# A change to a kernel

A Trainium2 kernel in raw Bass. Each change is traced through the code before it is run; then its result is given, and at the end why.

## The inputs

From the reference program:

~~~python
D_MODEL = 1024
BATCH = 1
SEQ = 512
DEPTH = 2
SSM_WIDTH = D_MODEL // 2
SSM_GROUP = 16
SSM_GROUPS = SSM_WIDTH // SSM_GROUP
SSM_STATE = 64
POOL_WIDTH = D_MODEL // 2
POOL_WINDOWS = (2, 4, 8, 16)
POOL_GROUP = POOL_WIDTH // len(POOL_WINDOWS)
HEAD_DIM = 64
N_HEADS = (D_MODEL // 2) // HEAD_DIM
N_KV_HEADS = 2
GQA_GROUP = N_HEADS // N_KV_HEADS
ATTN_WIDTH = N_HEADS * HEAD_DIM
KV_WIDTH = N_KV_HEADS * HEAD_DIM
BRANCH_WIDTH = D_MODEL // 2
N_BRANCH = 3
CMP_BLOCK = 32
CMP_STRIDE = 16
CMP_HIDDEN = 256
SEL_BLOCK = 64
SEL_TOP = 16
WINDOW = 512
Q_BLOCK = 64
ROPE_THETA = 10000.0
FF_HIDDEN = -(-8 * D_MODEL // (3 * 256)) * 256
DEEPNORM_ALPHA = (2 * DEPTH) ** 0.25
DEEPNORM_BETA = (8 * DEPTH) ** -0.25
LN_EPS = 1e-5
NEG = -1e30
IN_SIZES = (SSM_WIDTH, POOL_WIDTH, ATTN_WIDTH) + (KV_WIDTH,) * 6 + (3 * N_HEADS, N_BRANCH * D_MODEL)
IN_WIDTH = sum(IN_SIZES)
IN_OFFSETS = tuple(sum(IN_SIZES[:i + 1]) for i in range(len(IN_SIZES) - 1))
~~~

The reference program's inputs, by name, type and shape:

~~~text
x: float32 [1, 512, 1024]
positions: int32 [1, 512]
w_in: float32 [2, 1024, 5400]
ssm_a_re: float32 [2, 32, 64]
ssm_a_im: float32 [2, 32, 64]
ssm_log_dt: float32 [2, 32]
ssm_b_re: float32 [2, 32, 64, 16]
ssm_b_im: float32 [2, 32, 64, 16]
ssm_c_re: float32 [2, 32, 16, 64]
ssm_c_im: float32 [2, 32, 16, 64]
ssm_d: float32 [2, 512]
ssm_w_glu: float32 [2, 512, 1024]
pool_w: float32 [2, 4, 128, 128]
pool_scale: float32 [2, 512]
cmp_pos: float32 [2, 2, 32, 64]
cmp_w1: float32 [2, 2, 2048, 256]
cmp_b1: float32 [2, 2, 256]
cmp_w2: float32 [2, 2, 256, 64]
w_branch: float32 [2, 3, 512, 1024]
w_out: float32 [2, 1024, 1024]
ln_g: float32 [2, 2, 1024]
ln_b: float32 [2, 2, 1024]
ffn_w_in: float32 [2, 1024, 5632]
ffn_w_out: float32 [2, 2816, 1024]
~~~

## The kernel

This version passes the check below. Parts that the changes do not touch are left out, as marked.

~~~python
import math
from contextlib import ExitStack
import numpy as np
import concourse.bass as bass
from concourse import mybir
D, S, L, P = 1024, 512, 2, 128
KD = D // P
FF = 2816
KF = FF // P
HD, CH, NCMP, CSTR = 64, 256, 31, 16
NP = 32
SG, SC, SN = 32, 16, 64
TAP, NCH = 8, S // 8
# ... lines 14 to 24 left out
NA1, NA2, NB1, NB2, NGL, NC, NO, NF, NG = 6, 4, 2, 4, 4, 10, KD, 2 * KF, KF
OA1 = 0
OA2 = OA1 + NA1
# ... lines 28 to 35 stand in the diff
OG = OF + NF
NSLAB = OG + NG
ACT_OUTS = OGL
# ... lines 39 to 54 left out
def build_program(nc, wstream, w1s, smalls, norms, consts, xin, pos, out):
# ... lines 56 to 60 left out
    ADD, SUB, MUL, MAX, MIN = ALU.add, ALU.subtract, ALU.mult, ALU.max, ALU.min
# ... lines 62 to 66 left out
    def place(name, at, shape, dt=f32):
        n = 1
        for d in shape[1:]:
            n *= d
        used[name] = (at, at + n)
        return nc.alloc_sbuf_tensor_at(name, shape, dt, offset=base + 4 * at)
# ... lines 73 to 83 left out
    xh = own("xh", [P, KD, S], f32r)
    xl = own("xl", [P, KD, S], f32r)
# ... lines 86 to 102 left out
    ys_at = top[0]
# ... lines 104 to 108 left out
    sin_t = own("sin_t", [P, S])
# ... lines 110 to 124 left out
    at = big_at + 8192 + 10 * S
# ... lines 126 to 139 left out
    ta = more("ta", [P, 576])
    tb = more("tb", [P, 576])
# ... lines 142 to 145 left out
    at = big_at + 4096
# ... lines 147 to 151 left out
    at = xf_at
# ... lines 153 to 157 left out
    at = big_at + 8192
# ... lines 159 to 169 left out
    kam = place("kam", ys_at, [SC, 8, P])
    skip = place("skip", ys_at + 1024, [SC, SG, SC])
    at = ys_at
    zpm = more("zpm", [P, 2, 2, S // 2])
# ... lines 174 to 179 stand in the diff
    rt1 = place("rt1", big_at + 20480 + 512, [P, S])
    rt2 = place("rt2", big_at + 20480 + 1024, [P, S])
    at = big_at + 12288
# ... lines 183 to 188 left out
    qraw_a = place("qraw_a", big_at + 11776, [P, S])
# ... lines 190 to 213 left out
    with ctx:
        ps = ctx.enter_context(nc.psum_tensor("ps", [P, 8, S], f32))
        def sem(name):
            return ctx.enter_context(nc.semaphore(name))
        raw_loaded = [sem("raw_loaded_even"), sem("raw_loaded_odd")]
        hi_ready, lo_ready, slab_done = sem("hi_ready"), sem("lo_ready"), sem("slab_done")
        act_out_freed, dve_out_freed = sem("act_out_freed"), sem("dve_out_freed")
        x_in = [sem("x_in_%d" % g) for g in range(4)]
        x_hi, x_ready = sem("x_hi"), sem("x_ready")
        consts_in, small_in = sem("consts_in"), sem("small_in")
        w1_in = [sem("w1_keys_in"), sem("w1_values_in")]
        rope_arg, rope_done = sem("rope_arg"), sem("rope_done")
        toep_zero = sem("toep_zero")
        qgate_psum, qgate_copied, qgate_tok, qgate_tanh = (sem(n) for n in ("qgate_psum", "qgate_copied", "qgate_tok", "qgate_tanh"))
        k_shifted, krot_done = [sem("k_rope_shifted"), sem("k_cmp_shifted")], sem("krot_done")
        vtok_psum, vtok_ready = sem("vtok_psum"), sem("vtok_ready")
        z_perm, z_ready = sem("z_perm"), sem("z_ready")
        z2_in = [sem("z2_keys_in"), sem("z2_values_in")]
        hid_tok, hid_copied, hid_psum, hid_biased, hid_ready = (
            sem(n) for n in ("hid_tok", "hid_copied", "hid_psum", "hid_biased", "hid_ready"))
        kc_psum, kc_ready = sem("kc_psum"), sem("kc_ready")
        masks_ready = sem("masks_ready")
        gelu_arg, gelu_tanh = sem("gelu_arg"), sem("gelu_tanh")
# ... lines 237 to 244 stand in the diff
        x_state_psum, x_state_taken, h_ready, y_psum, y8_ready, yt_psum, yfm_in = (sem(n) for n in ("x_state_psum", "x_state_taken", "h_ready", "y_psum", "y8_ready", "yt_psum", "yfm_in"))
        ygelu_ready, ys_hi, ys_ready = sem("ygelu_ready"), sem("ys_hi"), sem("ys_ready")
        qrot_psum, q_shifted, q_ready = sem("qrot_psum"), sem("q_shifted"), sem("q_ready")
        cs_psum, cs_taken, cs_shift, cs_exp, cs_ready, cs_tpsum, cs_tready = (
            sem(n) for n in ("cs_psum", "cs_taken", "cs_shift", "cs_exp", "cs_ready", "cs_tpsum", "cs_tready"))
        s_psum, s_max, s_exp, s_ratio, p_first, p_second, s_tpsum, pt_first, pt_second, o_psum, o_hi, o_ready = (
            sem(n) for n in ("s_psum", "s_max", "s_exp", "s_ratio", "p_first", "p_second", "s_tpsum", "pt_first", "pt_second", "o_psum", "o_hi", "o_ready"))
        pool_ready, mix_psum, mix_hi_ready, mix_ready = sem("pool_ready"), sem("mix_psum"), sem("mix_hi_ready"), sem("mix_ready")
        glu_tanh, glu_raw, glu_hi, glu_ready = sem("glu_tanh"), sem("glu_raw"), sem("glu_hi"), sem("glu_ready")
        mg_tanh, mg_raw, mg_hi, mg_ready = sem("mg_tanh"), sem("mg_raw"), sem("mg_hi"), sem("mg_ready")
        t_psum, ln_var, ln_sd, ln_scalars, ln_first, ln_second, xt_psum, ln_x = (
            sem(n) for n in ("t_psum", "ln_var", "ln_sd", "ln_scalars", "ln_first", "ln_second", "xt_psum", "ln_x"))
        ff_tanh, ff_raw, ff_hi, ff_ready = sem("ff_tanh"), sem("ff_raw"), sem("ff_hi"), sem("ff_ready")
        x_stored, x_back = sem("x_stored"), sem("x_back")
        out_done = sem("out_done")
# ... lines 260 to 267 left out
            return buf[:, 2 * half:2 * half + 2, 2 * P * g:2 * P * g + 2 * P].rearrange("p t (m j) -> p m t j", j=P)
# ... lines 269 to 275 stand in the diff
            n = P * (i % 8 // 2 + 1)
            return (2, n * kv) if n <= S // 2 else (2 + kv, 0)
# ... lines 278 to 284 stand in the diff
            a, b = SM[name]
# ... lines 286 to 289 left out
        def cnv(name):
            a, b = CN[name]
            return cn[:, a:b]
# ... lines 293 to 305 left out
        def _(sp):
# ... lines 307 to 311 left out
            for half in range(2):
                for g in range(4):
# ... lines 314 to 317 left out
                    part = slice(2 * half, 2 * half + 2), slice(2 * P * g, 2 * P * g + 2 * P)
# ... lines 319 to 321 left out
        def _(pool):
# ... lines 323 to 334 left out
            def tt(o, a, b, op):
                return pool.tensor_tensor(o, a, b, op)
# ... lines 337 to 346 left out
            for l in range(L):
# ... lines 348 to 382 left out
                def shift_q(j):
                    slab = first_slab(j - 1)
                    wait(act_out_freed, l * ACT_OUTS + 2 + (slab + 1))
                    q, q_shift, _ = att_bufs(j)
# ... lines 387 to 397 left out
        def _(pe):
            def products(bank, slot, blocks, hi, lo, first=True, last=True):
                for i, (blk, k) in enumerate(blocks):
                    wh = whi[:, slot, blk * P:blk * P + P]
                    wl = wlo[:, slot, blk * P:blk * P + P]
                    pe.matmul(ps[:, bank, :], wh, hi[:, k, :], start=first and i == 0, stop=False)
                    pe.matmul(ps[:, bank, :], wh, lo[:, k, :], start=False, stop=False)
                    m = pe.matmul(ps[:, bank, :], wl, hi[:, k, :], start=False, stop=last and i == len(blocks) - 1)
                return m
            def x_slab(h, c, bank, freed, o):
                pe.wait_ge(lo_ready, h * 2 + (c + 3))
                pe.wait_ge(freed, o)
                products(bank, c % 2, [(k, k) for k in range(KD)], xh, xl).then_inc(slab_done, 1)
            def x_quarter(n, half, g, x_before):
                cols = slice(2 * P * half, 2 * P * half + 2 * P)
# ... lines 413 to 486 left out
            ident = cnv("ident")
            for l in range(L):
                hl_ = l * (NSLAB // 2)
                ao = l * ACT_OUTS
# ... lines 491 to 524 left out
                def s5_turn(b, j):
                    if j:
                        pe.wait_ge(vt_ready, b)
# ... lines 528 to 531 left out
                    m.then_inc(vt_psum, 1)
                def s5_kernels(b, j):
                    if j:
                        pe.wait_ge(ka_copied, b)
                    pe.wait_ge(mats_ready[j % 2], l * 2 + (j // 2 + 1))
                    for q in range(2):
                        for g in range(4):
# ... lines 539 to 545 stand in the diff
                    pe.wait_ge(u8_in[j], (l + 1) * 16)
                    if j:
                        pe.wait_ge(x_state_taken, b)
                    for q in range(2):
                        for g in range(8):
                            par, gp = g % 2, g // 2
# ... lines 552 to 554 left out
                def s5_outputs(b, j):
                    pe.wait_ge(toep_in[j % 2], (l * 2 + (j // 2 + 1)) * 16)
                    pe.wait_ge(h_ready, b + 1)
                    if j == 0:
                        pe.wait_ge(kc_ready, l + 1)
                    pe.wait_ge(y8_ready, b + 1)
                    if j:
# ... lines 562 to 579 stand in the diff
                    for t in range(4):
                        m = pe.transpose(ps[:, bank, P * t:P * t + P], y8[:, t, :, :].rearrange("p g c -> p (g c)"), ident)
                    m.then_inc(yt_psum, 1)
# ... lines 583 to 591 stand in the diff
                for i in range(2):
                    for j in range(2):
                        rows = slice(64 * j, 64 * j + 2 * NP)
                        m = pe.transpose(ps[:, 6 + j, 2 * NP * i:2 * NP * i + 2 * NP], hidt[rows, P * i:P * i + P], ident[rows, rows])
                m.then_inc(hid_psum, 1)
                s5_turn(l * 4, 0)
# ... lines 598 to 603 stand in the diff
                    for m2 in range(2):
                        pe.matmul(ps[64 * h:64 * h + 64, 6, 0:NCMP], w2[:, m2, :], hgt[:, m2, NP * h:NP * h + NCMP],
                                  start=m2 == 0, stop=m2 == 1)
                for h in range(2):
                    for m2 in range(2):
                        m = pe.matmul(ps[NP * h:NP * h + NCMP, 7, 0:HD], hgt[:, 2 + m2, NP * h:NP * h + NCMP], w2[:, 2 + m2, :],
# ... lines 610 to 632 stand in the diff
                        m = pe.matmul(ps[:, bank, 2 * NP * t:2 * NP * t + 2 * NP], q[:, P * t:P * t + P], kct[:, :], start=True, stop=True)
                    m.then_inc(cs_psum, 1)
                def compressed_turned(j):
                    pc = att_bufs(j)[2]
                    for t in range(4):
                        m = pe.transpose(ps[0:2 * NP, 3, P * t:P * t + P], pc[:, t, :, :].rearrange("p v n -> p (v n)"), ident)
# ... lines 639 to 650 left out
                def turned(i):
# ... lines 652 to 654 left out
                    for k in range(t + 1):
                        for kv in range(2):
                            bank, at = turned_at(i, kv)
                            m = pe.transpose(ps[:, bank, at + P * k:at + P * k + P], prob[:, i % 3, kv, P * k:P * k + P], ident)
                    m.then_inc(s_tpsum, 1)
                def weighted(i):
# ... lines 661 to 672 left out
                    if br and t:
                        for t2 in range(t) if t == 1 else ():
                            pe.matmul(ps[:, 7, P * t2:P * t2 + P], vct[:, :], pct[:, P * t2:P * t2 + P], start=False, stop=False)
# ... lines 676 to 703 stand in the diff
                    if g > 1:
                        pe.wait_ge(mix_ready, l * 4 + g)
# ... lines 706 to 712 stand in the diff
                    if u == 6 and j < 3:
# ... lines 714 to 716 left out
                    if u == 2:
# ... lines 718 to 726 stand in the diff
                    if i == 2:
                        pe.wait_ge(yfm_in, l * 4 + 4)
                    if u == 2:
                        compressed_turned(j)
                    weighted(i)
                four = [(k, k) for k in range(4)]
                four_up = [(4 + k, k) for k in range(4)]
                with pe.Fori(0, NGL // 2) as i:
                    h = hl_ + OGL // 2 + i
                    pe.wait_ge(ys_ready, l * 4 + 4)
                    pe.wait_ge(act_out_freed, ao + ACT_OUTS + 2)
                    for c in range(2):
# ... lines 739 to 741 left out
                        products(2 * c + 1, c, four_up, ysh, ysl).then_inc(slab_done, 1)
                pe.wait_ge(mix_ready, l * 4 + 5)
                pe.wait_ge(dve_out_freed, do + DC + 2)
                for c in range(2 * NC):
                    q, pr = c % 5, c // 5
                    first = do + DC + 8 * pr
                    bank = (0, 2, 0, 1, 2)[q]
# ... lines 749 to 760 left out
                    products(bank + 1, c % 2, four_up, hi, lo).then_inc(slab_done, 1)
# ... lines 762 to 772 left out
        def _(act):
            def split_hi(h, c):
                act.wait_ge(raw_loaded[c % 2], (h + (c // 2 + 1)) * 16)
                act.wait_ge(slab_done, h * 2 + (c + 1))
                act.activation(whi[:, c % 2, :], raw[:, c % 2, :], ACT.Copy).then_inc(hi_ready, 1)
# ... lines 778 to 790 left out
            def gained(n, half, g, rt, last):
# ... lines 792 to 794 left out
                for m in range(2):
                    at = n % 2 * 16 + 2 * g + m
                    gain, shift = nrm[:, n // 2, at:at + 1], nrm[:, n // 2, at + 8:at + 9]
                    src = ps[:, turned_bank(half, g), 2 * P * m:2 * P * m + 2 * P].rearrange("p (t j) -> p t j", j=P)
# ... lines 799 to 818 left out
            for q in range(4):
                part = slice(2 * (q // 2), 2 * (q // 2) + 2), slice(4 * P * (q % 2), 4 * P * (q % 2) + 4 * P)
# ... lines 821 to 830 left out
            for l in range(L):
                hl_ = l * (NSLAB // 2)
                ao = l * ACT_OUTS
# ... lines 834 to 869 left out
                act.activation(gqt[:, :], ps[:, 7, :], ACT.Copy).then_inc(qgate_copied, 1)
# ... lines 871 to 876 left out
                def a2_out(i):
# ... lines 878 to 881 left out
                    x.then_inc(act_out_freed, 1)
                def store_u(i):
                    act.wait_ge(act_out_freed, ao + 2 + (OA2 + i + 1))
# ... lines 885 to 890 left out
                def s5_turned(b):
                    act.wait_ge(vt_psum, b + 1)
                    act.activation(vt[:, :, :, :].rearrange("p q g n -> p (q g n)"), ps[:, 4:6, :].rearrange("p b n -> p (b n)"), ACT.Copy)\
                       .then_inc(vt_ready, 1)
                def s5_kernels(b):
                    act.wait_ge(ka_psum, b + 1)
                    for g in range(4):
# ... lines 898 to 904 stand in the diff
                    rows = scr_k[j].rearrange("c g x -> (c g) x")
                    src = bass.AP(tensor=rows.tensor, offset=rows.offset + SC, ap=[[SC, TAP], [2 * P, SC * 8], [1, P]])
                    act.dma_start(toeps[j % 2][:, :, :], src).then_inc(toep_in[j % 2], 16)
# ... lines 908 to 923 left out
                for j in range(2):
                    rows = slice(64 * j, 64 * j + 2 * NP)
                    x = act.activation(hidt[rows, :], ps[rows, 6, 0:CH], ACT.Copy)
                x.then_inc(hid_copied, 1)
                def s5_outputs(b, j):
                    act.wait_ge(y_psum, b + 1)
# ... lines 930 to 937 stand in the diff
                    act.activation(yfm[:, j, :].rearrange("p (h t n) -> p h t n", h=2, t=4),
                                   ps[:, bank, :].rearrange("p (t h n) -> p h t n", h=2, t=4), ACT.Copy).then_inc(yfm_in, 1)
                def b1_split(i):
                    split_hi(hl_ + OB1 // 2, i)
                def u_out(i, n, bank):
                    slab_out(hl_, n)
                    act.activation(upool[:, i, :], ps[:, bank, :], ACT.Copy).then_inc(act_out_freed, 1)
                def gate_out(g, n, bank):
                    slab_out(hl_, n)
                    act.activation(gates[:, g, :], ps[:, bank, :], ACT.Tanh, scale=0.5).then_inc(act_out_freed, 1)
                def query_out(j, n, bank):
# ... lines 949 to 958 stand in the diff
                for i in range(4):
                    x = act.activation(hid[:, i, :], ps[:, 6 + i // 2, 2 * NP * (i % 2):2 * NP * (i % 2) + 2 * NP], ACT.Identity, bias=b1[:, i:i + 1])
                x.then_inc(hid_biased, 1)
                b1_split(1)
                s5_turned(l * 4)
# ... lines 964 to 967 left out
                b1_out(0)
                b1_split(2)
# ... lines 970 to 1001 stand in the diff
                    act.activation(pc[:, :, :, :], pc[:, :, :, :], ACT.Exp).then_inc(cs_exp, 1)
# ... lines 1003 to 1010 left out
                def scale(i):
                    n = P * (i % 8 // 2 + 1)
                    act.wait_ge(s_ratio, l * 32 + (i + 1))
                    act.activation(prob[:, i % 3, 0, 0:n], prob[:, i % 3, 0, 0:n], ACT.Copy, scale=tiny[:, 52 + 2 * (i % 3):53 + 2 * (i % 3)])\
                       .then_inc(p_first, 1)
# ... lines 1016 to 1047 stand in the diff
                    if u == 1:
                        if j < 3:
                            query_out(j + 1, n, 6)
# ... lines 1051 to 1054 left out
                    if u == 2:
                        act.wait_ge(cs_tpsum, b + 1)
                        act.activation(pct[:, :], ps[0:2 * NP, 3, :], ACT.Copy).then_inc(cs_tready, 1)
# ... lines 1058 to 1065 stand in the diff
                        mix_hi(2 * u - 12)
                        mix_hi(2 * u - 11)
                heads_out(3)
                with act.Fori(0, NGL // 2) as i:
                    h = hl_ + OGL // 2 + i
                    for c in range(2):
# ... lines 1072 to 1075 left out
                        act.activation(glh[:, ds(i * 2 + c, 1), :].rearrange("p a n -> p (a n)"), gv[:, :], ACT.Copy, scale=0.5).then_inc(glu_hi, 1)
                def merged_hi(pr):
                    act.wait_ge(mg_raw, l * 4 + pr + 1)
                    act.activation(mgh[:, 2 * pr:2 * pr + 2, :], acc[:, :, :], ACT.Copy, scale=0.5 / ALPHA).then_inc(mg_hi, 1)
# ... lines 1080 to 1110 left out
        def _(dve):
            def split_lo(h, c):
                dve.wait_ge(hi_ready, h * 2 + (c + 1))
                dve.tensor_tensor(wlo[:, c % 2, :], raw[:, c % 2, :], whi[:, c % 2, :].bitcast(f32), SUB).then_inc(lo_ready, 1)
            def slab_out(h, c):
                dve.wait_ge(slab_done, h * 2 + (c + 3))
            def tt(o, a, b, op):
                return dve.tensor_tensor(o, a, b, op)
# ... lines 1119 to 1175 left out
            def halves(n, half, g, rt, last):
                if last:
                    if g % 2:
                        dve.wait_ge(xt_psum, n * 8 + 4 * half + g + 1)
                        for m in range(2):
                            at = n % 2 * 16 + 2 * g + m
                            src = ps[:, turned_bank(half, g), 2 * P * m:2 * P * m + 2 * P].rearrange("p (t j) -> p t j", j=P)
# ... lines 1183 to 1239 left out
                dve.tensor_copy(identb[:, :], cnv("ident")).then_inc(masks_ready, 1)
# ... lines 1241 to 1255 left out
            for l in range(L):
                hl_ = l * (NSLAB // 2)
                ao = l * ACT_OUTS
# ... lines 1259 to 1308 left out
                def input_mats(b, j):
                    dve.drain()
                    if l and j == 0:
                        dve.wait_ge(x_stored, l * 64)
                    if j > 1:
                        dve.wait_ge(vt_psum, b - 1)
                    if j == 1:
                        dve.wait_ge(hid_tok, l + 1)
                    vmat, g4 = vmats[j % 2], slice(4 * j, 4 * j + 4)
                    t1, t2 = ta[:, 0:512].rearrange(v4, g=4, c=SC), tb[:, 0:512].rearrange(v4, g=4, c=SC)
                    cmul(vmat[:, 0, :, :].rearrange("p g (t c) -> p g t c", c=SC), vmat[:, 1, :, :].rearrange("p g (t c) -> p g t c", c=SC),
                         over(lam, 0, 8, j), over(lam, 1, 8, j), taps(bch[:, 0, g4, :], 8), taps(bch[:, 1, g4, :], 8), t1, t2).then_inc(vmat_ready, 1)
                def output_mats(b, j):
                    dve.drain()
                    if j > 1:
                        dve.wait_ge(y_psum, b - 1)
                    wmat = wmats[j % 2]
                    t1, t2 = ta[:, :].rearrange(v4, g=4, c=SC), tb[:, :].rearrange(v4, g=4, c=SC)
                    cmul(wmat[:, 0, :, :].rearrange("p g (t c) -> p g t c", c=SC), wmat[:, 1, :, :].rearrange("p g (t c) -> p g t c", c=SC),
                         over(lam, 0, 9, j), over(lam, 1, 9, j), taps(par_c("cre", j), 9), taps(par_c("cim", j), 9), t1, t2, neg_i=True)\
# ... lines 1329 to 1338 stand in the diff
                    z = z2[:, j, :, :].rearrange("p h n -> p (h n)")
                    for a in range(2):
                        n = S - 8 * a
                        x = tt(zb[:, j, a, 0:n].rearrange("p (n t) -> p n t", t=8), z[:, 8 * a:S].rearrange("p (n t) -> p n t", t=8),
                               bc(smv("pos")[:, 16 * j + 8 * a:16 * j + 8 * a + 8], 1, n // 8), ADD)
# ... lines 1344 to 1350 left out
                dve.tensor_scalar(gq[:, :, :].rearrange("p t c -> p (t c)"), gq[:, :, :].rearrange("p t c -> p (t c)"), 1.0, 0.5, ADD, MUL)
# ... lines 1352 to 1357 stand in the diff
                def key_parts():
# ... lines 1359 to 1362 left out
                def scan(b, j):
                    g4 = slice(4 * j, 4 * j + 4)
                    dve.drain()
                    if j == 0:
                        dve.wait_ge(eph_ready, l + 1)
                    dve.wait_ge(x_state_psum, b + 1)
# ... lines 1369 to 1375 stand in the diff
                        dve.tensor_tensor_scan(gsc[:, q, :, :].rearrange("p g n -> p (g n)"), r8m[:, g4, :].rearrange("p g n -> p (g n)"),
                                               srot[:, q, :, :].rearrange("p g n -> p (g n)"), 0.0, MUL, ADD)
                    dve.drain()
                    if j:
                        dve.wait_ge(y_psum, b)
                    v3 = "p (g n) -> p g n"
                    cmul4(hst[:, 0, :, 1:NCH + 1], hst[:, 1, :, 1:NCH + 1], eph[:, 0, g4, :], eph[:, 1, g4, :], gsc[:, 0, :, :], gsc[:, 1, :, :],
                          [x.rearrange(v3, g=4) for x in temps]).then_inc(h_ready, 1)
                def hidden_gelu():
# ... lines 1385 to 1387 left out
                    dve.drain()
# ... lines 1389 to 1402 stand in the diff
                    dve.tensor_scalar(kct[rows, NP * h:NP * h + NCMP], ps[rows, 6, 0:NCMP], 0.5, None, MUL)
                for h in range(2):
                    rows = slice(NP * h, NP * h + NCMP)
# ... lines 1406 to 1429 stand in the diff
                        dve.wait_ge(qrot_psum, l + 1)
# ... lines 1431 to 1437 stand in the diff
                    q = att_bufs(j)[0]
# ... lines 1439 to 1447 left out
                def compressed_in(j, bank):
                    dve.wait_ge(cs_psum, l * 4 + (j + 1))
                    pc = att_bufs(j)[2]
                    tt(pc[:, :, :, :], ps[:, bank, 0:8 * NP].rearrange("p (t v n) -> p t v n", v=2, n=NP), over_heads("cadd"), ADD).then_inc(cs_taken, 1)
# ... lines 1452 to 1487 left out
                def gelu_in(j):
                    dve.wait_ge(yfm_in, l * 4 + (j + 1))
# ... lines 1490 to 1495 left out
                def gelu_out(j):
                    dve.wait_ge(gelu_tanh, l * 5 + (j + 2))
                    dve.scalar_tensor_tensor(ygt[:, :], ygt[:, :], 1.0, yfm[:, j, :], ADD, MUL).then_inc(ygelu_ready, 1)
                def gelu_low(j):
                    dve.wait_ge(ys_hi, l * 4 + (j + 1))
                    dve.scalar_tensor_tensor(ysl[:, j, :].rearrange("p (n t) -> p n t", t=TAP), ygt[:, :].rearrange("p (t n) -> p n t", n=NCH), 0.5,
# ... lines 1502 to 1511 stand in the diff
                def pool_sums(k, g):
                    w, src, dst = 1 << k, (upool, pla, plb, pla)[k], (pla, plb, pla, plb)[k]
                    dve.drain()
                    tt(dst[:, g, w:S], src[:, g, w:S], src[:, g, 0:S - w], ADD)
                    dve.tensor_copy(dst[:, g, 0:w], src[:, g, 0:w])
# ... lines 1517 to 1524 left out
                def mix_low(g):
                    dve.wait_ge(mix_hi_ready, l * 4 + (g + 1))
                    dve.scalar_tensor_tensor(pll[:, g, :], ps[:, mix_bank(g), :], smv("psc")[:, g:g + 1], plh[:, g, :].bitcast(f32), MUL, SUB)\
# ... lines 1528 to 1534 stand in the diff
                    if i < 31:
# ... lines 1536 to 1539 left out
                        max_part(i + 2)
# ... lines 1541 to 1548 stand in the diff
                        gelu_in(j)
# ... lines 1550 to 1588 left out
                for c in range(2 * NC):
# ... lines 1590 to 1595 left out
                    if q in (0, 1):
                        dst = (acc, tmp)[q]
                        gate = 2 * pr + 8 * (1 - q)
# ... lines 1599 to 1645 left out
def packed(v):
    f = np.float32
    w_in, w_br = v["w_in"], v["w_branch"]
    heads = np.concatenate([np.r_[h * HD:(h + 1) * HD] for j in range(4) for h in (j, j + 4)])
    stream = np.zeros((L, NSLAB, P, 8, P), f)
    def chunks(w, cols):
        return w[:, cols].reshape(-1, P, len(cols)).transpose(1, 0, 2)
    for l in range(L):
        n = 0
        def put(*parts):
            nonlocal n
            at = 0
            for part in parts:
                stream[l, n, :, at:at + part.shape[1], :] = part
                at += part.shape[1]
            n += 1
        def cols(a):
            return np.arange(a, a + P)
        for a in (1792, 2048, 1536, 1664, 1920, 2176):
            put(chunks(w_in[l], cols(a)))
        for j in range(4):
            put(chunks(w_in[l], cols(P * j)))
# ... lines 1668 to 1683 stand in the diff
        for m in range(0, 8, 2):
            for b in (1, 0):
                put(chunks(br[b], cols(P * m)), chunks(br[b], cols(P * (m + 1))))
            for c in (0, 1):
                put(chunks(w_in[l], cols(gate0 + P * (16 + m + c))))
# ... lines 1689 to 1736 left out
    rot = np.zeros((P, P), f)
# ... lines 1738 to 1770 left out
~~~

## The check

Each version is built for the chip and then run in the instruction-level simulator with its race detector on. The run must end, and the outputs must be finite and agree with the reference within bounds. A version can fail by a data race, a semaphore race, a deadlock, NaN or inf, wrong values, a read of memory that it has not written, or a refusal by the build. The simulator fills memory that was never written with NaN and refuses most reads of bytes that still belong to an earlier tile.

## Change 1, to the kernel above

~~~diff
--- before.py
+++ after.py
@@ -28,8 +28,7 @@
 OB1 = OA2 + NA2
 OB2 = OB1 + 4 * NB1
 OGL = OB2 + 4 * NB2
-OQ0 = OB1 + 6
-OAT = OB2 + 1
+OAT = OB1 + 12
 OC = OGL + NGL
 OO = OC + 2 * NC
 OF = OO + NO
@@ -174,6 +173,7 @@
     z2 = more("z2", [P, 2, 2, S // 2])
     zb = more("zb", [P, 2, 2, S])
     assert at <= ys_at + 4096
+    sct = place("sct", ys_at + 2048, [P, 4, 256])
     hid = place("hid", big_at + 20480 + 1024, [P, 4, 2 * NP])
     hgt = place("hgt", big_at + 20480 + 1280, [P, 4, 2 * NP])
     hidt = place("hidt", big_at + 20480 + 1536, [P, CH])
@@ -237,8 +237,8 @@
         dt_ready, angle_ready, sincos_ready = (sem(n) for n in ("dt_ready", "angle_ready", "sincos_ready"))
         lam_ready, eph_ready = (sem(n) for n in ("lam_ready", "eph_ready"))
         u_stored, u8_in = sem("u_stored"), [sem("u8_in_%d" % j) for j in range(4)]
-        mats_even_ready, vt_psum, vt_ready, ka_psum, ka_copied, ka_ready, k_stored, k_zeroed = (
-            sem(n) for n in ("mats_even_ready", "vt_psum", "vt_ready", "ka_psum", "ka_copied", "ka_ready", "k_stored", "k_zeroed"))
+        mats_even_ready, vt_psum, vt_ready, ka_psum, ka_copied, k_stored, k_zeroed = (
+            sem(n) for n in ("mats_even_ready", "vt_psum", "vt_ready", "ka_psum", "ka_copied", "k_stored", "k_zeroed"))
         mats_ready = [mats_even_ready, sem("mats_odd_ready")]
         vmat_ready = sem("vmat_ready")
         toep_in = [sem("toep_in_even"), sem("toep_in_odd")]
@@ -269,7 +269,11 @@
         def block_view(buf, half, g):
             return buf[:, 2 * g:2 * g + 2, 2 * P * half:2 * P * half + 2 * P].rearrange("p m (t j) -> p m t j", j=P)
         def b1_bank(i):
-            return (0, 0, 2, 4, 0, 4, 0, 4)[i]
+            return (0, 4, 0, 2, 4, 0, 2, 4, 0, 2, 0)[i]
+        def unit_part(j, u):
+            if j == 3 or u < 2:
+                return u // 2, 4 * (u % 2), 4 * (u % 2) + 4
+            return ((1, 0, 3), (1, 3, 6), (1, 6, 8), (2, 0, 2), (2, 2, 5), (2, 5, 8))[u - 2]
         def sbank(i):
             return 4 if i % 2 == 0 else 0
         def turned_at(i, kv):
@@ -278,7 +282,7 @@
         def mix_bank(g):
             return 4 + g % 2
         def first_slab(j):
-            return OAT + 4 * j
+            return OAT + 3 * j
         def att_bufs(j):
             return qraws[j % 2], qsh_b if j else qsh_a, pc_b if j else pc_a
         def smv(name, *shape):
@@ -539,7 +543,10 @@
                             for par in range(2):
                                 rows = slice(64 * par, 64 * par + 64)
                                 m = pe.matmul(ps[2 * SC * g:2 * SC * g + SC, 2 + par, 0:P], bch[rows, q, 4 * j + g, :], wmats[j % 2][rows, q, g, 0:P],
-                                              start=q == 0, stop=q == 1)
+                                              start=q == 0, stop=False)
+                    for g in range(4):
+                        for par in range(2):
+                            m = pe.matmul(ps[2 * SC * g:2 * SC * g + SC, 2 + par, 0:SC], ident[0:SC, 0:SC], skip[:, 8 * j + 2 * g + par, :], start=False, stop=True)
                     m.then_inc(ka_psum, 1)
                 def s5_states(b, j):
                     pe.wait_ge(vt_ready, b + 1)
@@ -562,18 +569,21 @@
                         pe.wait_ge(yfm_in, b)
                     tp, wm, u = toeps[j % 2], wmats[j % 2], u8s[j]
                     def o(gp, par, h):
+                        if j == 3:
+                            return ps[64 * h:64 * h + 64, 3, 256 * par + 64 * gp:256 * par + 64 * gp + 64]
                         return ps[64 * h:64 * h + 64, 6 + par, 64 * gp:64 * gp + 64]
                     for gp in range(4):
                         for par in range(2):
                             for h in range(2):
-                                pe.matmul(o(gp, par, h), u[:, 2 * gp + par, :], tp[:, 2 * gp + par, 64 * h:64 * h + 64], start=gp == 0, stop=False)
+                                pe.matmul(o(gp, par, h), u[:, 2 * gp + par, :], tp[:, 2 * gp + par, 64 * h:64 * h + 64],
+                                          start=gp == 0 and (j < 3 or par == 0), stop=False)
                     for gp in range(4):
                         for q in range(2):
                             for par in range(2):
                                 rows = slice(64 * par, 64 * par + 64)
                                 for h in range(2):
                                     m = pe.matmul(o(gp, par, h), hst[rows, q, gp, 0:NCH], wm[rows, q, gp, SC + 64 * h:SC + 64 * h + 64], start=False,
-                                                  stop=gp == 3 and q == 1)
+                                                  stop=gp == 3 and q == 1 and (j < 3 or par == 1))
                     m.then_inc(y_psum, 1)
                 def s5_back(b, bank):
                     pe.wait_ge(y8_ready, b + 2)
@@ -583,9 +593,11 @@
                 def b1_evicted(i):
                     return ao + OB1 + i + 3
                 def b1_slab(i):
-                    if i == 2:
-                        pe.wait_ge(ka_copied, l * 4 + 1)
-                    x_slab(hl_ + OB1 // 2, i, b1_bank(i), act_out_freed, b1_evicted(i - (1 if i < 2 else 2)))
+                    if i == 1:
+                        pe.wait_ge(vt_ready, l * 4 + 1)
+                    if b1_bank(i) == 2:
+                        pe.wait_ge(ka_copied, l * 4 + i // 3)
+                    x_slab(hl_ + OB1 // 2, i, b1_bank(i), act_out_freed, b1_evicted(i - 2))
                 a2_slab(3)
                 pe.wait_ge(qgate_tanh, l + 1)
                 pe.wait_ge(hid_copied, l + 1)
@@ -598,6 +610,7 @@
                 b1_slab(0)
                 pe.wait_ge(vtok_ready, l + 1)
                 s5_kernels(l * 4, 0)
+                b1_slab(1)
                 pe.wait_ge(hid_ready, l + 1)
                 w2 = smv("w2", 4, HD)
                 for h in range(2):
@@ -610,23 +623,22 @@
                                       start=m2 == 0, stop=m2 == 1)
                 m.then_inc(kc_psum, 1)
                 s5_states(l * 4, 0)
-                b1_slab(1)
+                b1_slab(2)
+                b1_slab(3)
                 s5_turn(l * 4 + 1, 1)
-                b1_slab(2)
                 for j in range(3):
                     s5_outputs(l * 4 + j, j)
                     s5_states(l * 4 + j + 1, j + 1)
-                    if j == 0:
-                        pe.wait_ge(act_out_freed, b1_evicted(2))
+                    pe.wait_ge(act_out_freed, b1_evicted(3 * j + 3))
                     s5_kernels(l * 4 + j + 1, j + 1)
+                    if j == 2:
+                        pe.matmul(ps[:, 5, :], cnv("rot"), qraw_a[:, :], start=True, stop=True).then_inc(qrot_psum, 1)
+                    b1_slab(3 * j + 4)
+                    s5_back(l * 4 + j, 6)
                     if j < 2:
-                        b1_slab(2 * j + 3)
-                        s5_back(l * 4 + j, 6)
-                        b1_slab(2 * j + 4)
-                        pe.wait_ge(act_out_freed, b1_evicted(2 * j + 3))
+                        b1_slab(3 * j + 5)
+                        b1_slab(3 * j + 6)
                         s5_turn(l * 4 + j + 2, j + 2)
-                b1_slab(7)
-                s5_back(l * 4 + 2, 6)
                 def compressed_scores(j, bank):
                     q = att_bufs(j)[0]
                     for t in range(4):
@@ -676,28 +688,23 @@
                         m = pe.matmul(ps[:, 7, P * t:P * t + P], vct[:, :], pct[:, P * t:P * t + P], start=False, stop=i % 8 == 7)
                     if i % 8 == 7:
                         m.then_inc(o_psum, 1)
-                def half_slab(n, part):
-                    if part == 0:
+                def part_slab(n, k0, k1):
+                    if k0 == 0:
                         pe.wait_ge(lo_ready, l * NSLAB + (n + 3))
                         pe.wait_ge(act_out_freed, ao + (n + 2))
-                    m = products(6, n % 2, [(k, k) for k in range(4 * part, 4 * part + 4)], xh, xl, part == 0, part == 1)
-                    if part == 1:
+                    m = products(6, n % 2, [(k, k) for k in range(k0, k1)], xh, xl, k0 == 0, k1 == KD)
+                    if k1 == KD:
                         m.then_inc(slab_done, 1)
                 pe.wait_ge(ka_copied, l * 4 + 4)
-                pe.wait_ge(act_out_freed, ao + 2 + (OQ0 + 1))
-                pe.matmul(ps[:, 2, :], cnv("rot"), qraw_a[:, :], start=True, stop=True).then_inc(qrot_psum, 1)
-                pe.wait_ge(yfm_in, l * 4 + 3)
-                half_slab(OQ0 + 2, 0)
-                half_slab(OQ0 + 2, 1)
                 pe.wait_ge(masks_ready, 2)
                 pe.wait_ge(q_ready, l * 4 + 2)
                 compressed_scores(0, 3)
-                pe.wait_ge(act_out_freed, ao + (OQ0 + 4))
                 scores(0)
+                pe.wait_ge(act_out_freed, b1_evicted(10))
                 pe.wait_ge(x_state_taken, l * 4 + 4)
                 scores(1)
-                pe.wait_ge(act_out_freed, ao + (OQ0 + 5))
-                s5_outputs(l * 4 + 3, 3)
+                pe.wait_ge(yfm_in, l * 4 + 3)
+                part_slab(OB1 + 11, 0, KD)
                 def mix(g):
                     if g == 0:
                         pe.wait_ge(pool_ready, l + 1)
@@ -706,7 +713,6 @@
                     pe.matmul(ps[:, mix_bank(g), :], smv("wpool", 4, P)[:, g, :], pla[:, g, :], start=True, stop=True).then_inc(mix_psum, 1)
                 for i in range(32):
                     j, u = i // 8, i % 8
-                    n = first_slab(j) + u // 2
                     turned(i)
                     if u == 0 and j:
                         compressed_scores(j, 3)
@@ -718,9 +724,12 @@
                         pe.wait_ge(cs_ready, l * 4 + (j + 1))
                     if i == 0:
                         pe.wait_ge(cs_taken, l * 4 + 1)
+                        s5_outputs(l * 4 + 3, 3)
+                    if i == 1:
                         s5_back(l * 4 + 3, 3)
                     if j < 3 or u < 6:
-                        half_slab(n, u % 2)
+                        at, k0, k1 = unit_part(j, u)
+                        part_slab(first_slab(j) + at, k0, k1)
                     else:
                         mix(2 * u - 12)
                         mix(2 * u - 11)
@@ -898,7 +907,7 @@
                         x = act.activation(kam[:, 2 * g:2 * g + 2, :], ps[2 * SC * g:2 * SC * g + SC, 2:4, 0:P], ACT.Copy)
                     x.then_inc(ka_copied, 1)
                 def store_k(b, j):
-                    act.wait_ge(ka_ready, b + 1)
+                    act.wait_ge(ka_copied, b + 1)
                     act.dma_start(scr_k[j, :, :, P:2 * P], kam[:, :, :]).then_inc(k_stored, 16)
                 def load_toep(b, j):
                     act.wait_ge(k_stored, b * 16 + 16)
@@ -930,8 +939,9 @@
                     if j:
                         act.wait_ge(yt_psum, b)
                     for par in range(2):
+                        src = ps[:, 3, 256 * par:256 * par + 256] if j == 3 else ps[:, 6 + par, 0:256]
                         x = act.activation(y8[:, :, :, :].rearrange("p t (g q) c -> p q g t c", q=2)[:, par, :, :, :],
-                                           ps[:, 6 + par, 0:256].rearrange("p (g t c) -> p g t c", g=4, t=4), ACT.Copy)
+                                           src.rearrange("p (g t c) -> p g t c", g=4, t=4), ACT.Copy)
                     x.then_inc(y8_ready, 1)
                 def y_back(b, j, bank):
                     act.wait_ge(yt_psum, b + 1)
@@ -949,10 +959,13 @@
                     slab_out(hl_, n)
                     act.activation(att_bufs(j)[0][:, :], ps[:, bank, :], ACT.Copy, scale=SCALE).then_inc(act_out_freed, 1)
                 def b1_out(i):
-                    if i % 2 == 0:
-                        u_out(i // 2, OB1 + i, b1_bank(i))
+                    n, bank = OB1 + i, 6 if i == 11 else b1_bank(i)
+                    if i == 9:
+                        query_out(0, n, bank)
+                    elif i < 8 and i % 2 == 0:
+                        u_out(i // 2, n, bank)
                     else:
-                        gate_out(i // 2, OB1 + i, b1_bank(i))
+                        gate_out({8: 6, 10: 4, 11: 5}.get(i, i // 2), n, bank)
                 a2_out(3)
                 act.wait_ge(hid_psum, l + 1)
                 b1 = smv("b1")
@@ -970,32 +983,29 @@
                 s5_kernels(l * 4)
                 act.wait_ge(k_zeroed, 64)
                 store_k(l * 4, 0)
-                load_toep(l * 4, 0)
                 load_u(3)
                 b1_out(1)
                 b1_split(3)
-                s5_turned(l * 4 + 1)
+                load_toep(l * 4, 0)
                 b1_out(2)
                 b1_split(4)
+                b1_out(3)
+                b1_split(5)
+                s5_turned(l * 4 + 1)
                 for j in range(3):
                     b = l * 4 + j
                     s5_outputs(b, j)
                     s5_kernels(b + 1)
                     store_k(b + 1, j + 1)
+                    b1_out(3 * j + 4)
+                    b1_split(3 * j + 6)
+                    y_back(b, j, 6)
                     load_toep(b + 1, j + 1)
                     if j < 2:
-                        b1_out(2 * j + 3)
-                        b1_split(2 * j + 5)
-                        y_back(b, j, 6)
-                        if j == 0:
-                            b1_out(4)
-                        else:
-                            query_out(0, OQ0, 0)
-                        b1_split(2 * j + 6)
+                        for i in (3 * j + 5, 3 * j + 6):
+                            b1_out(i)
+                            b1_split(i + 2)
                         s5_turned(b + 2)
-                u_out(3, OQ0 + 1, 4)
-                split_hi(hl_, OQ0 + 3)
-                y_back(l * 4 + 2, 2, 6)
                 def compressed_exp(j):
                     act.wait_ge(cs_shift, l * 4 + (j + 1))
                     pc = att_bufs(j)[2]
@@ -1016,32 +1026,34 @@
                 def heads_out(j):
                     act.wait_ge(o_psum, l * 4 + (j + 1))
                     act.activation(nsh[:, j, :], ps[:, 7, :], ACT.Copy).then_inc(o_hi, 1)
-                gate_out(3, OQ0 + 2, 6)
                 compressed_exp(0)
                 exps(0)
                 exps(1)
                 scale(0)
-                s5_outputs(l * 4 + 3, 3)
+                b1_out(11)
                 def mix_hi(g):
                     act.wait_ge(mix_psum, l * 4 + (g + 1))
                     act.activation(plh[:, g, :], ps[:, mix_bank(g), :], ACT.Copy, scale=smv("psc")[:, g:g + 1]).then_inc(mix_hi_ready, 1)
                 for i in range(32):
                     j, u = i // 8, i % 8
                     b = l * 4 + j
-                    n = first_slab(j) + u // 2
                     act.wait_ge(s_tpsum, l * 32 + (i + 1))
                     w = P * (u // 2 + 1)
                     if u < 4:
                         act.activation(probt[:, i % 2, :, 0:w], ps[:, 2, 0:2 * w].rearrange("p (v n) -> p v n", v=2), ACT.Copy).then_inc(pt_first, 1)
                     else:
                         act.activation(probt[:, i % 2, 0, 0:w], ps[:, 2, 0:w], ACT.Copy).then_inc(pt_first, 1)
-                    if i == 0:
+                    if i == 1:
                         y_back(l * 4 + 3, 3, 3)
                     if u == 0 and j:
                         heads_out(j - 1)
                     if i < 31:
                         scale(i + 1)
-                    if u % 2 == 0 and not (j == 3 and u == 6):
+                    if i == 0:
+                        s5_outputs(l * 4 + 3, 3)
+                    at, k0, k1 = unit_part(j, u)
+                    n = first_slab(j) + at
+                    if k0 == 0 and at < 3:
                         split_hi(hl_, n + 1)
                     if i < 30:
                         exps(i + 2)
@@ -1058,8 +1070,8 @@
                         act.wait_ge(ygelu_ready, b + 1)
                         act.activation(ysh[:, j, :].rearrange("p (n t) -> p n t", t=TAP), ygt[:, :].rearrange("p (t n) -> p n t", n=NCH), ACT.Copy, scale=0.5)\
                            .then_inc(ys_hi, 1)
-                    if j < 3 and u in (3, 5, 7):
-                        gate_out(3 * j + 4 + u // 2 - 1, n, 6)
+                    if j < 3 and at and k1 == KD:
+                        gate_out(2 * j + 6 + at, n, 6)
                     if j == 3 and u in (1, 3, 5):
                         gate_out(13 + u // 2, n, 6)
                     if j == 3 and u > 5:
@@ -1329,10 +1341,6 @@
                         .then_inc(mats_ready[j % 2], 1)
                 def skips():
                     tt(skip[:, :, :], bc(cnv("ident")[0:SC, 0:SC], 1, SG), bc(smv("dsk")[0:SC, :], 2, SC), MUL)
-                def add_skip(b, j):
-                    dve.drain()
-                    dve.wait_ge(ka_copied, b + 1)
-                    tt(kam[:, :, 0:SC], kam[:, :, 0:SC], skip[:, 8 * j:8 * j + 8, :], ADD).then_inc(ka_ready, 1)
                 dve.memset(zb[:, :, 1, S - 8:S], 0.0)
                 def add_positions(j):
                     dve.wait_ge(z2_in[j], (l + 1) * 64)
@@ -1352,6 +1360,7 @@
                 input_blocks()
                 input_mats(l * 4, 0)
                 a2_lo(3)
+                skips()
                 output_mats(l * 4, 0)
                 def b1_lo(i):
                     split_lo(hl_ + OB1 // 2, i)
@@ -1369,7 +1378,7 @@
                     xs = [ps[:, 1, 4 * NCH * q:4 * NCH * (q + 1)] for q in range(2)]
                     er, ei = (eph[:, q, g4, :].rearrange("p g n -> p (g n)") for q in range(2))
                     sr, si = (srot[:, q, :, :].rearrange("p g n -> p (g n)") for q in range(2))
-                    temps = [x[:, a:a + 256] for x in (ta, tb) for a in (0, 256)]
+                    temps = [sct[:, a, :] for a in range(4)]
                     cmul4(sr, si, er, ei, xs[0], xs[1], temps, conj=True, taken=x_state_taken)
                     dve.drain()
                     for q in range(2):
@@ -1389,14 +1398,14 @@
                     dve.tensor_scalar(t, t, GELU_A, 1.0, MUL, ADD)
                     dve.drain()
                     tt(t, t, y, MUL).then_inc(gelu_arg, 1)
-                    skips()
                     dve.wait_ge(gelu_tanh, l * 5 + 1)
                     dve.scalar_tensor_tensor(t, t, 1.0, y, ADD, MUL).then_inc(hid_ready, 1)
                 b1_lo(1)
                 hidden_gelu()
-                add_skip(l * 4, 0)
                 input_mats(l * 4 + 1, 1)
                 b1_lo(2)
+                output_mats(l * 4 + 1, 1)
+                b1_lo(3)
                 dve.wait_ge(kc_psum, l + 1)
                 for h in range(2):
                     rows = slice(HD * h, HD * h + HD)
@@ -1406,24 +1415,16 @@
                     x = dve.tensor_scalar(vct[rows, HD * h:HD * h + HD], ps[rows, 7, 0:HD], 0.5, None, MUL)
                 x.then_inc(kc_ready, 1)
                 scan(l * 4, 0)
-                output_mats(l * 4 + 1, 1)
-                b1_lo(3)
                 b1_lo(4)
-                add_skip(l * 4 + 1, 1)
-                input_mats(l * 4 + 2, 2)
-                scan(l * 4 + 1, 1)
-                b1_lo(5)
-                output_mats(l * 4 + 2, 2)
-                b1_lo(6)
-                add_skip(l * 4 + 2, 2)
-                input_mats(l * 4 + 3, 3)
-                scan(l * 4 + 2, 2)
-                output_mats(l * 4 + 3, 3)
-                b1_lo(7)
+                for j in range(2):
+                    b1_lo(3 * j + 5)
+                    scan(l * 4 + j + 1, j + 1)
+                    b1_lo(3 * j + 6)
+                    input_mats(l * 4 + j + 2, j + 2)
+                    b1_lo(3 * j + 7)
+                    output_mats(l * 4 + j + 2, j + 2)
                 key_parts()
-                add_skip(l * 4 + 3, 3)
-                b1_lo(8)
-                scan(l * 4 + 3, 3)
+                b1_lo(11)
                 def rope(j):
                     q, q_shift, _ = att_bufs(j)
                     if j == 0:
@@ -1431,7 +1432,7 @@
                     else:
                         dve.wait_ge(q_shifted, l * 192 + 64 * j)
                     tt(qt1[:, :], q[:, :], cos_t[:, :], MUL)
-                    tt(q_shift[:, :], q_shift[:, :] if j else ps[:, 2, :], sin_t[:, :], MUL)
+                    tt(q_shift[:, :], q_shift[:, :] if j else ps[:, 5, :], sin_t[:, :], MUL)
                     dve.drain()
                     tt(q[:, :], qt1[:, :], q_shift[:, :], ADD)
                 def query_parts(j):
@@ -1502,10 +1503,11 @@
                                              ysh[:, j, :].rearrange("p (n t) -> p n t", t=TAP).bitcast(f32), MUL, SUB).then_inc(ys_ready, 1)
                 rope(0)
                 query_parts(0)
+                scan(l * 4 + 3, 3)
                 compressed_in(0, 3)
                 compressed_shift(0)
                 max_part(0)
-                split_lo(hl_, OQ0 + 3)
+                split_lo(hl_, OAT)
                 max_part(1)
                 scale(0)
                 compressed_scale(0)
@@ -1528,7 +1530,7 @@
                        .then_inc(mix_ready, 1)
                 for i in range(32):
                     j, u = i // 8, i % 8
-                    n = first_slab(j) + u // 2
+                    at, k0, k1 = unit_part(j, u)
                     if u > 3:
                         dve.wait_ge(s_tpsum, l * 32 + (i + 1))
                         dve.tensor_copy(probt[:, i % 2, 1, 0:P * (u // 2 + 1)], ps[:, 3, 0:P * (u // 2 + 1)]).then_inc(pt_second, 1)
@@ -1541,8 +1543,8 @@
                     if u == 0 and j:
                         compressed_in(j, 3)
                         compressed_shift(j)
-                    if u % 2 == 0 and not (j == 3 and u == 6):
-                        split_lo(hl_, n + 1)
+                    if k0 == 0 and at < 3:
+                        split_lo(hl_, first_slab(j) + at + 1)
                     if u == 1:
                         if j:
                             compressed_scale(j)
@@ -1668,16 +1670,21 @@
         gate0 = 2328
         def query(j):
             put(chunks(w_in[l], 1024 + heads[P * j:P * j + P]))
+        def gate(g):
+            put(chunks(w_in[l], cols(gate0 + P * g)))
         for j in range(4):
-            if j == 3:
-                query(0)
             put(chunks(w_in[l], cols(512 + P * j)))
-            put(chunks(w_in[l], cols(gate0 + P * j)))
-        for j in range(4):
-            if j < 3:
-                query(j + 1)
-            for c in range(3):
-                put(chunks(w_in[l], cols(gate0 + P * (4 + 3 * j + c))))
+            gate(j)
+        gate(6)
+        query(0)
+        gate(4)
+        gate(5)
+        for j in range(3):
+            query(j + 1)
+            gate(7 + 2 * j)
+            gate(8 + 2 * j)
+        for g in (13, 14, 15):
+            gate(g)
         for m in range(4):
             put(chunks(v["ssm_w_glu"][l], cols(P * m)), chunks(v["ssm_w_glu"][l], cols(512 + P * m)))
         br = [w_br[l, 0], w_br[l, 1], w_br[l, 2][heads]]
~~~

### Trace

1. Hunks in order.
- Constants: OQ0 removed; OAT = OB1+12. With OB1=10, OB2=18 and OGL=34, OAT=22.
- `sct` [P,4,256] at ys_at+2048; semaphore `ka_ready` removed.
- `b1_bank` has 11 entries; new `unit_part`; `first_slab` = OAT+3j.
- `s5_kernels` adds identity×`skip` matmuls into banks 2 and 3.
- `s5_outputs(3)` moves from banks 6/7 to bank 3.
- `b1_slab` waits change; the PE loop is reordered; rope goes to bank 5; `part_slab` replaces `half_slab`; outputs(3) moves to i==0 and back(3) to i==1.
- ACT: `store_k` waits `ka_copied`; `b1_out`, the splits and `gate_out` are renumbered.
- DVE: `add_skip` removed, `skips()` earlier, `sct` temps, scans reordered, rope reads bank 5.
- `packed` is reordered.

2. Does the stream match the consumers? Slots from OB1 are u0,g0,…,u3,g3,g6,query0,g4,g5. `b1_out` sends even i<8 to `u_out(i//2)`, 8→gate 6, 9→query 0, 10→4, 11→5. Then come query j+1, g(7+2j), g(8+2j). `gate_out(2 * j + 6 + at)` gives 7,8 / 9,10 / 11,12, and j=3 gives 13..15. The last slab is OAT+9+2=33=OGL-1. Index 11 never enters `b1_bank`, since bank 6 is chosen first.

3. `unit_part` for j<3 covers k 0–4, 4–8; 0–3, 3–6, 6–8; 0–2, 2–5, 5–8. Each slab is complete, at u=1, 4 and 7. Splits of the next slab come at u=0, 2 and 5. The u=5 split of first+3 needs slab first+1, finished at u=4; the u=2 split needs slab first, finished at u=1. At j=3, u=6, `at`=3 blocks the split.

4. `skip` sits at ys_at+1024 over z2's first words. `zpm` is 1024 words, `z2` 1024, `zb` 2048: exactly 4096 by the assert. `z2` is read by the DVE in `add_positions`; its call is in lines left out, but z-data must precede the hidden-layer work, and the only gap for it precedes `input_blocks()`. `skips()` then writes, and `output_mats` starts with `dve.drain()` before the `mats_ready` increment on which PE waits. So `skip` is complete before its first PE read.

5. Values of the skip: output rows 32g, bank 2+par, index 8j+2g+par; `kam[:, 2g:2g+2]` takes the banks in that order, matching the old `skip[:, 8*j:8*j+8]`. The matmul computes ident.T @ skip on K=16, M=16, N=16, f32, legal at quadrant starts. Group bits were set by q=0 `start`, so these add. `store_k` on `ka_copied` b+1 is enough, since no DVE write of `kam` remains. Reuse of `kam` for turn b+1 follows `load_toep`, which waits `k_stored`.

6. `sct` covers ys_at+2048..3072, that is zb's j=0 part. The first scan follows `hidden_gelu`, whose input passed through the hidden-layer matmuls (`hid_psum`, then `hid_biased`). The zb readers are therefore finished. scan(3) precedes the loop containing `gelu_low` in DVE order.

7. Banks. Slab i waits evicted(i-2). Slab 2 on bank 0 needs slab 0: met. Slab 3 on bank 2 needs `ka_copied` l*4+1: 3//3=1. Slab 6 needs 2 and slab 9 needs 3: met. Slab 4 on bank 4 follows states(1), which waited `vt_ready`. turn(2) needs slab 4 evicted: slab 6 waited evicted(4). kernels(j+1) waits evicted(3j+3), freeing bank 2 from slabs 3, 6 and 9. Slab 0 formerly waited evicted(-1), now evicted(-2); a2's banks are left out, so whether a2 slab 3 holds bank 0 cannot be settled.

8. Rope in bank 5: `b1_evicted(9)` covers query 0 in `qraw_a`; states(3) waited for vt to leave banks 4 and 5; slab 7 touches only bank 4. scores(0) on banks from 4 waits `q_ready`, which comes after rope(0) reads `ps[:, 5, :]`. Ordered.

9. Deadlock, first trip: PE runs kernels(0), slab 1, then waits `hid_ready`. ACT reaches `b1_out(1)` before any toep wait; DVE does b1_lo(1) then `hidden_gelu`. slab 3 needs lo(3), issued before DVE waits `kc_psum`; PE reaches kc before slabs 2 and 3. Trip j=0: lo5, scan1 (states(1) is before slab 4), lo6 (after b1_out(4)), input_mats(2), lo7 (after b1_out(5), slab 5 having lo5). turn(2) has its vmat. Trip j=2: slab 10 has lo10 from DVE's j=1 trip; lo11 needs split(11), done after b1_out(9). part_slab(11) needs lo11 and evicted(10); both arrive.

10. The moved outputs(3): PE waits `cs_taken`, so DVE has taken compressed scores from bank 3. ACT at i=0 writes `probt`, scales, then waits `y_psum`; PE issues outputs(3) after turned(0). back(3) waits `y8_ready`, so bank 3 was read; `compressed_turned(0)` at i=2 follows `yfm_in` l*4+4. h_ready 4 comes from scan(3), before the loop. No cycle. turned(i) adds bank 3 only at u>3.

11. Accumulation in bank 3: only gp=0, par=0 has `start`, for each h. `first_mm` clears the whole bank for its quadrants, so par=1 at columns 256.. finds clear bits and overwrites. A second start would have destroyed par 0; the condition `(j < 3 or par == 0)` closes that.

12. Row tiles: hst matmuls use rows 0–63 for par 0 and 64–127 for par 1, now both in bank 3. The skip matmul for par 1 uses rows 0–15 after kernels from rows 64–127, in the same quadrant of bank 3. The Trainium skill's PSUM page says different row tiles may not access one bank at the same time, and that software must order them; the earlier code kept par in separate banks. This is a real exposure on silicon. The tensor-engine page says matmuls start and complete in program order, while different row groups can overlap by a few ns. Whether the race detector models PE against PE is not shown, so it remains the chief risk of class B.

13. Aliasing: output_mats(1) now precedes the `kc_psum` wait, gates 4–6 are written earlier, and probt[0] may precede the reads of outputs(3). Their placements are left out and cannot be judged.

14. Weighing: counts, packing, bank waits and progress all close on printed lines. The riskiest access is outputs(3) in bank 3, protected from other engines by `cs_taken` and `y8_ready`, with the row-tile exposure open. A pass is the likelier forecast; a bank conflict or race is second.

Verdict before the run: it passes the check (chance of passing: 60 in 100).

### Result

The version failed with a data race.

~~~text
PsumBankConflict: PSUM bank conflict (core 0): PE WRITE(ps) and the earlier PE WRITE(ps) both use PSUM bank 3, partitions 0-31, and nothing orders them: the earlier instruction is PE instruction #1036 and engine PE is only synchronized with PE instructions through #985. PSUM collision: two Tensor Engine matmuls from different row tiles (stationary operands at SBUF partitions 0 and 64, tiling mode 64x64) write the same PSUM bank quadrant (partitions 0-63 and 0-63) without ordering. The PE array runs different row tiles of one tiling mode concurrently; on trn2 this is NRT error 1004 (PSUM_COLLISION) at 4 or more fp32 columns per matmul and silently wrong sums at 1-2 columns.
Prior Instruction I-1765 :  PE Matmult out=[dt.float32@ps_set+1536:[[4096, 64], [1, 64]]] in=[dt.float32@wmat_b_108_set+16:[[1152, 64], [1, 64]], dt.float32@hst_94_set:[[520, 64], [1, 64]]] start_tensor_calc=False stop_tensor_calc=False tile_size=(64, 64) tile_position=(0, 0) 
Current Instruction I-1767 :  PE Matmult out=[dt.float32@ps_set+1792:[[4096, 64], [1, 64]]] in=[dt.float32@wmat_b_108_set+73744:[[1152, 64], [1, 64]], dt.float32@hst_94_set+33280:[[520, 64], [1, 64]]] start_tensor_calc=False stop_tensor_calc=False tile_size=(64, 64) tile_position=(64, 0) 
~~~

## Trying a fix

Step 12 found it: I-1765 and I-1767 are the `hst` products of `s5_outputs(3)`, par 0 at offset 1536 and par 1 at 1792 of bank 3, row tiles 0 and 64. Par 1 must wait for par 0's completion; a semaphore does this and keeps bank 7 free.

~~~diff
--- before.py
+++ after.py
@@ -245,4 +245,5 @@
         x_state_psum, x_state_taken, h_ready, y_psum, y8_ready, yt_psum, yfm_in = (sem(n) for n in ("x_state_psum", "x_state_taken", "h_ready", "y_psum", "y8_ready", "yt_psum", "yfm_in"))
         ygelu_ready, ys_hi, ys_ready = sem("ygelu_ready"), sem("ys_hi"), sem("ys_ready")
+        y_even_psum = sem("y_even_psum")
         qrot_psum, q_shifted, q_ready = sem("qrot_psum"), sem("q_shifted"), sem("q_ready")
         cs_psum, cs_taken, cs_shift, cs_exp, cs_ready, cs_tpsum, cs_tready = (
@@ -578,11 +579,15 @@
                                 pe.matmul(o(gp, par, h), u[:, 2 * gp + par, :], tp[:, 2 * gp + par, 64 * h:64 * h + 64],
                                           start=gp == 0 and (j < 3 or par == 0), stop=False)
-                    for gp in range(4):
-                        for q in range(2):
-                            for par in range(2):
-                                rows = slice(64 * par, 64 * par + 64)
-                                for h in range(2):
-                                    m = pe.matmul(o(gp, par, h), hst[rows, q, gp, 0:NCH], wm[rows, q, gp, SC + 64 * h:SC + 64 * h + 64], start=False,
-                                                  stop=gp == 3 and q == 1 and (j < 3 or par == 1))
+                    for pars in ((0, 1),) if j < 3 else ((0,), (1,)):
+                        if pars == (1,):
+                            m.then_inc(y_even_psum, 1)
+                            pe.wait_ge(y_even_psum, l + 1)
+                        for gp in range(4):
+                            for q in range(2):
+                                for par in pars:
+                                    rows = slice(64 * par, 64 * par + 64)
+                                    for h in range(2):
+                                        m = pe.matmul(o(gp, par, h), hst[rows, q, gp, 0:NCH], wm[rows, q, gp, SC + 64 * h:SC + 64 * h + 64], start=False,
+                                                      stop=gp == 3 and q == 1 and (j < 3 or par == 1))
                     m.then_inc(y_psum, 1)
                 def s5_back(b, bank):
~~~

All par 0 products of turn 3 complete before the first par 1 product starts, so row tiles 0 and 64 no longer meet in bank 3. The wait depends only on earlier PE work, so it cannot deadlock; its count rises once per layer. The new semaphore replaces the removed `ka_ready`. Sums keep their order per element. The remaining risk is an overlap hidden behind this message, such as `probt` against operands of the moved outputs, or layer 1. A pass is likelier. Chance of passing: 68 in 100.

The patched version passed the check.

The run confirms that ordering the two row tiles in bank 3 clears the message and that nothing behind it fails; the patched version was not run on a chip. The patch cures the fault. It gives up overlap between the two row tiles' state products of turn 3. The forecast's "before the first par 1 product starts" is too wide: par 1's `tp` products still come before the wait; only its `hst` products follow it.

## Why change 1 failed

The deciding rule is in the Trainium skill's PSUM page: different row tiles may not access one bank at the same time, and software must order them. Before the change, `6 + par` kept the two row tiles in separate banks, so no wait was needed. By the error that the page reports as measured, a chip would be harmed too, although this kernel was not run on one.

The trace in hindsight. Step 12 found the very pair: "hst matmuls use rows 0–63 for par 0 and 64–127 for par 1, now both in bank 3." It called this a real exposure. It then left it as a risk because "Whether the race detector models PE against PE is not shown", and step 14 forecast a pass.

The evidence was enough to decide that the pair is a fault. `o` and `rows` both depend on `par`, `h` gives the two the same quadrants, no wait lies between them, and each matmul writes 64 columns. The tensor-engine page's program order of starts and ends does not cancel the PSUM page's rule, since the same page lets row tiles run concurrently. Step 12's "overlap by a few ns" misreads that page: about 4 ns is the gap between the starts, so the two matmuls overlap for most of their run.

Step 11's bit arithmetic is right but concerns only accumulation. Step 14's "protected from other engines" is true, and the step says that the row-tile exposure stays open; its false step is to forecast a pass over that exposure. Its claim that the bank waits all close on printed lines is also too wide, since step 7 left the bank of slab 0 unsettled.

Step 12's second suspicion, skip matmuls on rows 0–15 after kernel matmuls on rows 64–127 in bank 3, also stands in the patched version. The simulator accepted it there; on a chip it is not run and unclear.

To carry over. When a change packs matmul outputs that had separate PSUM banks into one bank, check whether their operands lie in different row tiles of one tiling mode while writing the same quadrants. If so, count it as a fault unless a wait or an explicit drain orders them, however correct the accumulate flags are.
